# A change to a kernel

A Trainium2 kernel in Tile. Each change is traced through the code before it is run; then its result is given, and at the end why.

## The inputs

From the reference program:

~~~python
D_MODEL = 1024
BATCH = 1
SEQ = 256
DEPTH = 2
N_META = 16
HG_HEADS = 8
HG_DK = 128
HG_DV = D_MODEL // HG_HEADS
HG_DIM_K = HG_HEADS * HG_DK
HG_DIM_V = HG_HEADS * HG_DV
CHUNK = 16
PAD_FRONT = (-N_META) % CHUNK
CONV_DIM = D_MODEL
CONV_WIDTH = 31
D_FF = 2816
N_EXPERTS = 8
TOP_K = 2
D_FF_EXPERT = 3584
N_DENSE = (DEPTH + 1) // 2
N_MOE = DEPTH // 2
DN_ALPHA = (2 * DEPTH) ** 0.25
DN_BETA = (8 * DEPTH) ** -0.25
LN_EPS = 1e-5
RMS_EPS = 1e-6
OFF_Q = 0
OFF_F = OFF_Q + HG_DIM_K
OFF_I = OFF_F + HG_DIM_K
OFF_OG = OFF_I + HG_DIM_V
OFF_CV = OFF_OG + HG_DIM_V
OFF_CG = OFF_CV + CONV_DIM
OFF_GA = OFF_CG + CONV_DIM
OFF_GB = OFF_GA + D_MODEL
IN_COLS = OFF_GB + D_MODEL
kernel_name = "hgrn2_conformer_gated_moe_deepnorm"
~~~

The reference program's inputs, by name, type and shape:

~~~text
x: float32 [1, 256, 1024]
meta_tokens: float32 [16, 1024]
ln_in_g: float32 [1024]
ln_in_b: float32 [1024]
w_in: float32 [2, 1024, 8192]
lower_bounds: float32 [2, 1024]
hg_norm_g: float32 [2, 1024]
w_hg_out: float32 [2, 1024, 1024]
conv_w: float32 [2, 31, 1024]
conv_b: float32 [2, 1024]
conv_ln_g: float32 [2, 1024]
conv_ln_b: float32 [2, 1024]
w_conv_out: float32 [2, 1024, 1024]
w_out: float32 [2, 1024, 1024]
ln1_g: float32 [2, 1024]
ln1_b: float32 [2, 1024]
ffn_w_gate: float32 [1, 1024, 2816]
ffn_w_up: float32 [1, 1024, 2816]
ffn_w_down: float32 [1, 2816, 1024]
moe_router: float32 [1, 1024, 8]
moe_w_gate: float32 [1, 8, 1024, 3584]
moe_w_up: float32 [1, 8, 1024, 3584]
moe_w_down: float32 [1, 8, 3584, 1024]
ln2_g: float32 [2, 1024]
ln2_b: float32 [2, 1024]
~~~

## The kernel

This version passes the check below. Parts that the changes do not touch are left out, as marked.

~~~python
from contextlib import ExitStack
import concourse.bass as bass
import concourse.tile as tile
from concourse import mybir
from concourse.masks import make_identity
F32 = mybir.dt.float32
F32R = mybir.dt.float32r
I32 = mybir.dt.int32
U8 = mybir.dt.uint8
AF = mybir.ActivationFunctionType
ALU = mybir.AluOpType
AX = mybir.AxisListType
PSUM = bass.MemoryType.PSUM
P = 128
D = 1024
KB = D // P
NM = 16
S = 256
T = NM + S
NH = 8
TAPS = 31
PADL = TAPS - 1
FF = 2816
NE = 8
FFE = 3584
ALPHA = 4.0 ** 0.25
LN_EPS = 1e-5
RMS_EPS = 1e-6
HW = 302 * 4
CW = 256
CAP = 128
SLIM = 64
GR = 1024
RAW = 6
MID = 3
BP = (2, 3, 3, 4)
NF, NS = (0, 2), (1,)
TWO = 100
CUT = 768
WIDE = [0] * 21 + [1] * 21
# ... lines 41 to 46 stand in the diff
    return ap.bitcast(F32)
class Halves:
    def __init__(self, tiles):
        self.t = tiles
    def blk(self, b, lo=0, hi=None):
        t = self.t[b // 4]
        return t[:, b % 4, lo:t.shape[2] if hi is None else hi]
class Priced:
    def __init__(self, eng, owner):
        self.eng, self.owner = eng, owner
    def __getattr__(self, nm):
        f = getattr(self.eng, nm)
        def call(out, *a, **k):
            n = 1
            for d in out.shape[1:]:
                n *= d
            self.owner.t_dve += 0.1 + n / 960.0
            return f(out, *a, **k)
        return call
class Tables:
    SETS = {AF.Exp: "natural_log_exp_and_others", AF.Ln: "natural_log_exp_and_others",
            AF.Silu: "silu_and_others", AF.Tanh: "silu_and_others"}
    def __init__(self, eng):
        self.eng, self.now = eng, None
    def need(self, func):
        need = self.SETS.get(func, self.now)
        if need != self.now:
            self.now = need
            self.eng.preload_act_table_set(need)
    def activation(self, out, in_, func, **k):
        self.need(func)
        return self.eng.activation(out, in_, func, **k)
class Trunk:
    def __init__(self, ctx, tc, I, out, dbg=None):
        self.ctx, self.tc, self.nc, self.I, self.out = ctx, tc, tc.nc, I, out
# ... lines 82 to 84 left out
        self.rawp = pool("raw", RAW)
# ... lines 86 to 88 left out
        self.sp = pool("small", 2)
        self.dp = tc.tile_pool(name="mixer", bufs=1)
        self.mp = None
        self.ps = pool("psum", 3, space=PSUM)
# ... lines 93 to 108 left out
    def tmp(self, shape, dt=F32):
        return self.tp.tile(shape, dt, tag="tmp", name=self.name("tmp"))
    def mm(self, shape=(P, 512)):
        return self.ps.tile(list(shape), F32, tag="mm", name=self.name("mm"))
# ... lines 113 to 150 left out
    def dumph(self, name, hv, n, lo=None):
        if name in self.dbg:
            for i in range(2):
# ... lines 154 to 156 left out
                if lo is not None:
                    self.nc.vector.tensor_tensor(t, a, f32(lo.t[i]), op=ALU.add)
# ... lines 159 to 161 left out
    def split_half(self, hi, lo, src):
        self.A.activation(hi, src, AF.Copy, scale=0.5)
        self.V.scalar_tensor_tensor(lo, src, 0.5, f32(hi), op0=ALU.mult, op1=ALU.subtract)
    def split(self, hi, lo, src, eng=None):
        self.A.activation(hi, src, AF.Copy)
        (eng or self.V).tensor_tensor(lo, src, f32(hi), op=ALU.subtract)
    def plan(self):
        I = self.I
# ... lines 170 to 172 left out
        def rows(w, r0, r1, c0):
            for a in range(r0, r1, 4 * P):
                piece(w, a, min(a + 4 * P, r1), c0)
        def both(*units):
            for a in range(0, D, 4 * P):
                for w, c0 in units:
                    piece(w, a, a + 4 * P, c0)
        def layer(l):
            wi = I["w_in"][l]
            mat = {n: (wi, i * D) for i, n in enumerate(["Q", "F", "I", "OG", "CV", "CG", "GA", "GB"])}
            mat["CO"], mat["HO"], mat["WO"] = [(I[n][l], 0) for n in ("w_conv_out", "w_hg_out", "w_out")]
            at = lambda n, j: (mat[n][0], mat[n][1] + j * CW)
            pair = lambda j: [("CG", j), ("CV", j)]
            qfi = lambda a: [(n, j) for n in "FIQ" for j in (a, a + 1)]
            all4 = lambda *ns: [(n, j) for n in ns for j in range(4)]
            order = pair(0) + pair(1) + qfi(0) + pair(2) + pair(3) + qfi(2) + all4("OG", "GB", "CO", "GA", "HO", "WO")
            while order:
                if order[0] in (("CG", 0), ("CO", 0)):
                    both(at(*order.pop(0)), at(*order.pop(0)))
                else:
                    w, c = at(*order.pop(0))
                    rows(w, 0, D, c)
        layer(0)
        gate, up, wd = [I[n][0] for n in ("ffn_w_gate", "ffn_w_up", "ffn_w_down")]
        both((gate, 0), (up, 0))
        for j in range(1, FF // CW):
            rows(gate, 0, D, j * CW)
            rows(up, 0, D, j * CW)
        for c in range(4):
# ... lines 202 to 208 stand in the diff
    def load_ahead(self, upto):
        while len(self.loaded) < min(upto, len(self.units)):
            src = self.units[len(self.loaded)]
            src = src() if callable(src) else src
            t = self.rawp.tile([P, GR], F32, tag="raw", name=self.name("raw"))
            k, n = src.shape[1], src.shape[2]
            v = t[:, :k * n].rearrange("p (k n) -> p k n", k=k)
            self.nc.sync.dma_start(v, src)
            self.loaded.append((t, k, n))
    def prep(self, upto):
        while len(self.ready) < min(upto, len(self.units)):
            i = len(self.ready)
            self.load_ahead(i + 1 + RAW)
            t, k, n = self.loaded[i]
            self.loaded[i] = None
            hi = self.wp.tile([P, GR], F32R, tag="whi", name=self.name("whi"))
            lo = self.wp.tile([P, GR], F32R, tag="wlo", name=self.name("wlo"))
            m = k * n
            self.split(hi[:, :m], lo[:, :m], t[:, :m], self.nc.gpsimd if self.lo_pool(i) else self.V)
            self.ready.append([a[:, :m].rearrange("p (k n) -> p k n", k=k) for a in (hi, lo)])
    def lo_pool(self, i):
        if i >= DENSE:
            return i % POOLMOE == 1
        return i != 1 and i < 93 or 156 <= i < 244
    def take(self, n):
        i = self.used
        self.used += n
        self.prep(self.used)
        return [(hi[:, k, :], lo[:, k, :]) for hi, lo in self.ready[i:i + n] for k in range(hi.shape[1])]
    def gemm(self, x, lo, n, evac, psums=None, start=True, stop=True, kmap=None, kouter=False, before=None):
# ... lines 239 to 242 left out
        ps = psums or [self.mm((P, n)) for _ in range(2)]
        its = [(i, c) for i in range(k) for c in range(2)] if kouter else [(i, c) for c in range(2) for i in range(k)]
        for j, (i, c) in enumerate(its):
# ... lines 246 to 248 left out
            a = slice(c * P, (c + 1) * P)
# ... lines 250 to 256 left out
            if j % k == k - 1:
                self.prep(self.used + SPLIT - (3 if j < k else 2))
# ... lines 259 to 262 left out
    def gemm_both(self, x, n, evacs, other, before=None):
        nc = self.nc
        ps = [[f((P, n)) for _ in range(2)] for f in (self.mm, other)]
        for i in range(KB):
# ... lines 267 to 278 left out
            if i % 2:
                self.flush()
                self.prep(self.used + BP[i // 2])
# ... lines 282 to 287 left out
        nc, cp, I = self.nc, self.cp, self.I
# ... lines 289 to 295 left out
    def level_bits(self):
        nc, cp = self.nc, self.cp
        a, b = [self.tmp([P, P], I32) for _ in range(2)]
        nc.gpsimd.iota(a, pattern=[[1, P]], base=0, channel_multiplier=0)
        nc.gpsimd.iota(b, pattern=[[0, P]], base=0, channel_multiplier=1)
        x = self.tmp([P, P])
# ... lines 302 to 306 left out
    def level_masks(self):
# ... lines 308 to 311 left out
        for h in (1, 2, 4, 8, 16, 32, 64):
            if h in (4, 32):
                yield
            f = self.tmp([P, P])
            self.V.tensor_scalar(f, x, float(h), None, op0=ALU.is_ge)
            self.V.scalar_tensor_tensor(self.masks[h], x, float(2 * h), f, op0=ALU.is_ge, op1=ALU.is_lt)
    def params(self):
        nc, cp, I = self.nc, self.cp, self.I
        first = self.tmp([2 * KB, P])
        for i, nm in enumerate(("ln_in_g", "ln_in_b")):
# ... lines 322 to 343 left out
        def late():
# ... lines 345 to 347 left out
            for l, t in enumerate(taps):
# ... lines 349 to 352 left out
        self.params_late = late
# ... lines 354 to 357 left out
    def lower_bound(self):
# ... lines 359 to 361 left out
        t = self.tmp([P, 6, 8])
# ... lines 363 to 367 left out
        v.tensor_tensor(e0, a0, m, op=ALU.subtract)
        v.tensor_tensor(e1, a1, m, op=ALU.subtract)
        self.A.activation(t[:, 1:3, :], t[:, 1:3, :], AF.Exp)
        yield
        v.tensor_tensor(s, e0, e1, op=ALU.add)
# ... lines 373 to 375 left out
        v.tensor_tensor(self.lb, p0, p1, op=ALU.add)
        v.tensor_tensor(self.lb, self.lb, p0, op=ALU.subtract)
        v.tensor_scalar(self.omlb, self.lb, -1.0, 1.0, op0=ALU.mult, op1=ALU.add)
# ... lines 379 to 395 left out
        nc, I = self.nc, self.I
# ... lines 397 to 406 left out
    def input_norm(self, first):
# ... lines 408 to 418 left out
        nc.vector.tensor_scalar(last[:k], last[:k], mv[:k, 0:1], rs[:k], op0=ALU.subtract, op1=ALU.mult)
        nc.vector.tensor_scalar(t1, t1, mv1[:, 0:1], rs1, op0=ALU.subtract, op1=ALU.mult)
# ... lines 421 to 423 left out
        gb = self.tmp([P, 2 * KB])
        nc.vector.tensor_copy(gb, pt[:, :2 * KB])
        hi, lo = self.halves(T, F32R, "h_hi"), self.halves(T, F32R, "h_lo")
        late = []
        def block(b):
            if b == KB:
                late.pop()()
# ... lines 431 to 434 left out
            f = self.tmp([P, T])
            g, c = gb[:, b:b + 1], gb[:, KB + b:KB + b + 1]
            nc.vector.tensor_scalar(f, pt, g, c, op0=ALU.mult, op1=ALU.add)
            self.A.activation(hi.blk(b), f, AF.Copy)
            if late:
                late.pop()()
            late.append(lambda: self.V.tensor_tensor(lo.blk(b), f, f32(hi.blk(b)), op=ALU.subtract))
        return (hi, lo), block
    def norm_sums(self, s, r, first, eng=None):
# ... lines 444 to 448 left out
        else:
            q = self.tmp(list(r.shape))
            self.A.activation(q, r, AF.Square)
            eng = eng or self.V
            eng.tensor_tensor(s1, s1, r, op=ALU.add)
            eng.tensor_tensor(s2, s2, q, op=ALU.add)
# ... lines 455 to 457 left out
    def rstd(self, mu, e2, n):
        v = self.tmp([P, n])
        self.A.activation(v, mu, AF.Square)
        self.V.tensor_tensor(v, e2, v, op=ALU.subtract)
# ... lines 462 to 472 left out
    def post_norm(self, r, s, g, b):
# ... lines 474 to 476 left out
        q = self.tmp([P, T])
# ... lines 478 to 483 left out
        v = self.tmp([P, T])
        rs = self.tp.tile([P, T], F32, tag="rstd", name=self.name("rstd"), bufs=1)
        ahead = 4
        def shift(i):
            self.V.tensor_tensor(r.blk(i), r.blk(i), mu, op=ALU.subtract)
        self.A.activation(v, mu, AF.Square)
        shift(0)
        self.V.tensor_tensor(v, e2, v, op=ALU.subtract)
# ... lines 492 to 497 left out
        for i in range(KB):
            t = self.tmp([P, T])
            c = self.col(b, i)
            self.V.scalar_tensor_tensor(t, r.blk(i), self.col(g, i), rs, op0=ALU.mult, op1=ALU.mult)
            if i % 2:
                self.A.activation(t, t, AF.Identity, bias=c)
                self.A.activation(hi.blk(i), t, AF.Copy)
                nc.gpsimd.tensor_tensor(lo.blk(i), t, f32(hi.blk(i)), op=ALU.subtract)
            else:
                self.A.activation(hi.blk(i), t, AF.Identity, bias=c)
                low.append(lambda t=t, c=c, i=i: self.V.scalar_tensor_tensor(
                    lo.blk(i), t, c, f32(hi.blk(i)), op0=ALU.add, op1=ALU.subtract))
# ... lines 510 to 514 left out
    def residual(self, r, h, i):
        self.A.activation(r.blk(i), f32(h[0].blk(i)), AF.Copy, scale=ALPHA)
        self.V.scalar_tensor_tensor(r.blk(i), f32(h[1].blk(i)), ALPHA, r.blk(i), op0=ALU.mult, op1=ALU.add)
    def add_to(self, r, ps, b, s):
        x = r.blk(b)
        self.V.tensor_tensor(x, x, ps, op=ALU.add)
        if b < KB - 1:
            self.norm_sums(s, x, b == 0)
    def conv(self, l, u, ready, s, t0, n, out):
        nc = self.nc
        cw = self.cw[l]
        for j in range(4):
# ... lines 527 to 530 left out
            for tap in range(TAPS):
                for c in range(2):
# ... lines 533 to 535 left out
                    if tap == 0:
                        self.V.tensor_scalar(acc[c], src, w, self.col("conv_b", b, l), op0=ALU.mult, op1=ALU.add)
                    else:
                        self.V.scalar_tensor_tensor(acc[c], src, w, acc[c], op0=ALU.mult, op1=ALU.add)
# ... lines 540 to 554 left out
        for y in ys:
            self.V.tensor_tensor(y, y, mu, op=ALU.subtract)
# ... lines 557 to 560 left out
        for b, y in enumerate(ys):
            self.A.activation(y, y, AF.Silu, scale=self.col("conv_ln_g", b, l), bias=self.col("conv_ln_b", b, l))
            self.split(hi.blk(b), lo.blk(b), y, nc.gpsimd)
    def forget(self, l, j, f, k):
# ... lines 565 to 567 left out
        def evac(i, ps):
            if i == 0:
                t["e"], t["z"], t["ps"] = self.tmp([P, 2, T]), self.tmp([P, 2, T]), ps
# ... lines 571 to 578 left out
            V.scalar_tensor_tensor(e, z, 0.0, e, op0=ALU.min, op1=ALU.subtract)
            V.tensor_tensor(z, e, z, op=ALU.subtract)
            self.pend.append(lambda: gates(e, z))
        def gates(e, z):
            ff, kk = f[:, b0:b0 + 2, :], k[:, b0:b0 + 2, :]
            self.A.activation(ff, e, AF.Exp)
            self.A.activation(kk, z, AF.Exp)
            if l:
                for x in range(2):
                    b = 2 * j + x
                    lb, om = self.lb[:, b:b + 1], self.omlb[:, b:b + 1]
                    V.tensor_scalar(ff[:, x, :], ff[:, x, :], om, lb, op0=ALU.mult, op1=ALU.add)
                    self.A.activation(kk[:, x, :], kk[:, x, :], AF.Copy, scale=om)
# ... lines 592 to 601 left out
    def attention(self, hf, f, k, q):
        nc, V = self.nc, self.V
        H = slice(4 * hf, 4 * hf + 4)
# ... lines 605 to 609 left out
        def products(h):
            b = banks[h] = []
            n = P // 2 if h else P
            for w in [slice(0, P), slice(P, S)] + ([slice(S, T)] if h <= 8 else []):
                kw = w.stop - w.start
                m = n * kw // P
                if w.start == 0 or w.start == S or not h:
                    p = self.ca()
                    at = 0
                qw = later(q, w, h)
                d = p[:kw, at:at + 4 * m].rearrange("p (a n) -> p a n", a=4)
                for i in range(4):
                    nc.tensor.matmul(d[:, i, :], k[:, i, w], qw[:, i], start=True, stop=True)
                at += 4 * m
                b.append((d, w, kw))
                self.t_pe += 0.5 if h else 0.9
        def keep(h):
            m = self.masks[h]
            for (d, w, kw), dst in zip(banks.pop(h), (a0[:, :, 0:P], a1[:, :, 0:P], a2)):
                x = later(dst, slice(0, kw), h)
                mk = later(m[:kw, None, :kw], slice(0, kw), h)
                sh = list(x.shape)
                V.copy_predicated(x, mk.to_broadcast(sh), d.rearrange("p a (m h) -> p a m h", m=sh[2]))
        def join(h):
            def parts(x):
# ... lines 635 to 637 left out
                v = x[:, :, :S].rearrange("p a (m r h) -> p a m r h", r=2, h=h)
# ... lines 639 to 642 left out
            if h < P:
                V.tensor_tensor(qr, qr, fl.to_broadcast(list(qr.shape)), op=ALU.mult)
            V.tensor_tensor(kl, kl, fr.to_broadcast(list(kl.shape)), op=ALU.mult)
            if h < P:
                V.tensor_tensor(fr, fr, fl, op=ALU.mult)
        def products_128():
            p = banks[P] = self.ca((P, 4, P))
            for i in range(4):
                nc.tensor.matmul(p[:, i, :], k[:, i, :P], q[:, i, P:S], start=True, stop=True)
            self.t_pe += 0.9
        def products_256():
            p = banks[S] = self.ca((P, 2, 4, NM))
            for blk in range(2):
                for i in range(4):
                    nc.tensor.matmul(p[:, blk, i, :], k[:, i, blk * P:(blk + 1) * P], q[:, i, S:T], start=True, stop=True)
            self.t_pe += 0.7
        def keep_256():
            p = banks.pop(S)
            V.tensor_copy(a0[:, :, S:T], p[:, 0])
# ... lines 662 to 666 left out
        steps += [(lambda: join(P // 2), products_128, lambda: self.A.activation(a0[:, :, P:S], banks.pop(P), AF.Copy)),
# ... lines 668 to 678 left out
    def heads(self, l, sog, o, t0, n):
# ... lines 680 to 682 left out
        for hd in range(NH + 1):
            if prev:
                ph, pp, sq = prev
# ... lines 686 to 688 left out
            if hd < NH:
# ... lines 690 to 692 left out
                nc.tensor.matmul(p[:, S:T], self.v[:NM, 2, hd, :], self.att2[:, hd, :], start=False, stop=True)
                cur = hd, p
            self.t_pe += 1.3
            if prev:
                rs = self.tmp([P, n])
                self.A.activation(rs, ms, AF.Ln, bias=self.eps[:, 1:2], scale=float(D // P))
                self.A.activation(rs, rs, AF.Exp, scale=-0.5)
                f = self.tmp([P, n])
                V.scalar_tensor_tensor(f, pp[:, t0:T], self.col("hg_norm_g", ph, l), rs, op0=ALU.mult, op1=ALU.mult)
# ... lines 702 to 704 left out
            if cur:
                sq = self.tmp([P, n])
# ... lines 707 to 710 left out
    def mixer(self, l, h, before=None, residual=None):
# ... lines 712 to 723 left out
        def gate(i, ps, j):
            sg[j, i] = self.tmp([P, T])
            self.A.activation(sg[j, i], ps, AF.Tanh, scale=0.5)
        def value(i, ps, j):
            V.scalar_tensor_tensor(u.blk(2 * j + i, PADL, T + PADL), sg.pop((j, i)), 1.0, ps, op0=ALU.add, op1=ALU.mult)
            if i:
                ready.add(j)
# ... lines 731 to 773 left out
        def conv_out(i, ps, j):
            b = 2 * j + i
            V.scalar_tensor_tensor(m.blk(b), m.blk(b), 1.0, ps, op0=ALU.add, op1=ALU.mult)
# ... lines 777 to 793 left out
        def merge(i, ps, j):
            b = 2 * j + i
            f = self.tmp([P, n])
            V.scalar_tensor_tensor(f, ga.blk(b), 1.0, ps, op0=ALU.add, op1=ALU.mult)
            V.tensor_tensor(f, f, m.blk(b), op=ALU.add)
# ... lines 799 to 801 left out
        for j, f in enumerate(each(merge)):
# ... lines 803 to 814 left out
    def ffn(self, h):
# ... lines 816 to 821 left out
        def gate(i, ps, j):
            gs[j, i] = self.tmp([P, T])
            self.A.activation(gs[j, i], ps, AF.Silu)
        def up(i, ps, j):
            f = self.tmp([P, T])
# ... lines 827 to 847 left out
    def bcast_rows(self, *names):
        nc = self.nc
        self.gb = {}
        for nm in names:
            t = self.four(F32)
            nc.gpsimd.dma_start(t, self.I[nm][1:2, :].to_broadcast([P, D]))
            self.gb[nm] = t
    def spread_rows(self, *names):
        nc = self.nc
        self.gb = {}
        rows = self.tmp([2 * len(names), D // 2])
        for i, nm in enumerate(names):
            self.gb[nm] = self.four(F32)
            nc.sync.dma_start(rows[2 * i:2 * i + 2], self.I[nm][1].rearrange("(c n) -> c n", c=2))
        def part(r, dst):
            ps = self.ca((P, 512))
            one = self.ident[:2 * len(names), r:r + 1].to_broadcast([2 * len(names), P])
            nc.tensor.matmul(ps, one, rows, start=True, stop=True)
            self.pend.append(lambda: self.A.activation(dst, ps, AF.Copy))
        self.tasks += [lambda r=2 * i + c, dst=self.gb[nm][:, c * 512:(c + 1) * 512]: part(r, dst)
                       for i, nm in enumerate(names) for c in range(2)]
    def router_weights(self):
        nc, cp = self.nc, self.cp
        self.rw = cp.tile([P, 2, KB, NE], F32, name="rw")
        g1 = [self.cols[:, self.colix[nm] + KB:self.colix[nm] + 2 * KB] for nm in ("ln1_g", "ln1_b")]
        for i in range(2):
            self.V.tensor_tensor(self.rw[:, i], self.rt, g1[i][:, :, None].to_broadcast([P, KB, NE]), op=ALU.mult)
        part = cp.tile([P, 2, NE], F32, name="rwp")
        for i in range(2):
            self.V.tensor_reduce(part[:, i], self.rw[:, i].rearrange("p k e -> p e k"), axis=AX.X, op=ALU.add)
        self.rsum = cp.tile([P, 2, NE], F32, name="rws")
        def total():
            ps = self.ca((P, 2, NE))
# ... lines 881 to 883 left out
    def residual_tok(self, h, res):
        nc = self.nc
        res += [self.hs.tile([P, D], F32, tag="wide", name=self.name("res"), bufs=2) for _ in range(2)]
        for b in range(KB):
            f = self.tmp([P, S])
            nc.vector.tensor_tensor(f, f32(h[0].blk(b, NM, T)), f32(h[1].blk(b, NM, T)), op=ALU.add)
# ... lines 890 to 895 left out
    def out_proj1(self, mx, res):
        nc = self.nc
        st = self.cp.tile([P, 2, 4, 6], F32, name="st1")
        lt = self.st((NE, S))
        self.logit = self.cp.tile([P, 2, NE], F32, name="logit")
        def logits(j):
# ... lines 902 to 906 left out
            t = self.tmp([P, 2, S])
# ... lines 908 to 913 left out
        late = []
        for j in range(4):
# ... lines 916 to 926 left out
            for tt in range(2):
# ... lines 928 to 930 left out
                nc.vector.tensor_tensor(v, ps[tt], v, op=ALU.add)
                nc.vector.bn_stats(st[:, tt, j, :], v)
                if tt == 0:
                    self.flush()
                    if j:
                        late.append(logits(j - 1))
                elif late:
                    late.pop()()
            self.prep(self.used + SPLIT - 2)
# ... lines 940 to 949 left out
        lts = self.tmp([NE, S])
        nc.vector.tensor_copy(lts, lt)
        lp = self.st((P, 2, NE))
        for tt in range(2):
            nc.tensor.transpose(lp[:, tt, :], lts[:, tt * P:(tt + 1) * P], self.ident[:NE, :NE])
        for tt in range(2):
            lg = self.logit[:, tt]
            nc.vector.scalar_tensor_tensor(lg, lp[:, tt], rs[:, tt:tt + 1], self.rsum[:, 1], op0=ALU.mult, op1=ALU.add)
            nc.vector.scalar_tensor_tensor(lg, self.rsum[:, 0], nm[:, tt:tt + 1], lg, op0=ALU.mult, op1=ALU.add)
        for tt in range(2):
            self.A.activation(res[tt], res[tt], AF.Identity, scale=rs[:, tt:tt + 1], bias=nm[:, tt:tt + 1])
        affine = [lambda eng, tt, nm=nm, op=op: eng.tensor_tensor(res[tt], res[tt], self.gb[nm], op=op)
                  for nm, op in (("ln1_g", ALU.mult), ("ln1_b", ALU.add))]
        for f in affine:
            f(nc.gpsimd, 0)
        self.affine = [lambda f=f: f(nc.vector, 1) for f in affine]
        return res
    def moe_consts(self):
        nc, cp, I = self.nc, self.cp, self.I
        self.iota = cp.tile([P, 2 * P], F32, name="iota")
        nc.gpsimd.iota(self.iota, pattern=[[1, 2 * P]], base=0, channel_multiplier=0, allow_small_or_imprecise_dtypes=True)
        self.fold = cp.tile([P, SLIM], F32, name="fold")
        for i in range(2):
            nc.vector.tensor_copy(self.fold[i * SLIM:(i + 1) * SLIM], self.ident[i * SLIM:(i + 1) * SLIM, i * SLIM:(i + 1) * SLIM])
        self.count_all, self.count_before = [cp.tile([P, P], F32R, name=nm) for nm in ("count_all", "count_before")]
        t = self.tmp([P, P])
        nc.gpsimd.memset(t, 1.0)
        nc.gpsimd.tensor_copy(self.count_all, t)
        nc.gpsimd.affine_select(out=t, in_=t, compare_op=ALU.is_ge, fill=0.0, base=-1, pattern=[[1, P]],
                                channel_multiplier=-1)
        nc.gpsimd.tensor_copy(self.count_before, t)
        self.tie = cp.tile([P, NE, NE], F32, name="tie")
        nc.gpsimd.memset(self.tie, 1.0)
        nc.gpsimd.affine_select(out=self.tie, in_=self.tie, compare_op=ALU.is_ge, fill=0.0, base=-1,
                                pattern=[[1, NE], [-1, NE]], channel_multiplier=0)
        self.rt = cp.tile([P, KB, NE], F32, name="rt")
        nc.gpsimd.dma_start(self.rt, I["moe_router"][0].rearrange("(k p) e -> p k e", p=P))
    def rank(self, out, x):
        v = self.nc.vector
        n = x.shape[1]
        sh = [P, n, NE, NE]
        gt, eq = self.tmp(sh), self.tmp(sh)
        xj, xe = x[:, :, None, :].to_broadcast(sh), x[:, :, :, None].to_broadcast(sh)
        v.tensor_tensor(eq, xj, xe, op=ALU.is_equal)
        v.tensor_tensor(gt, xj, xe, op=ALU.is_gt)
        v.tensor_tensor(eq, eq, self.tie[:, None].to_broadcast(sh), op=ALU.mult)
        v.tensor_tensor(gt, gt, eq, op=ALU.add)
        v.tensor_reduce(out, gt, axis=AX.X, op=ALU.add)
    def route(self):
        nc, cp = self.nc, self.cp
        v = nc.vector
        small = lambda nm, sh, dt=F32: cp.tile(sh, dt, name=nm)
        lg, rk, sel = self.logit, small("rk", [P, 2, NE]), small("sel", [P, 2, NE], F32R)
# ... lines 1003 to 1045 stand in the diff
        mx, ex, sm = small("mx", [P, 2]), small("ex", [P, 2, NE]), small("sm", [P, 2])
        v.tensor_reduce(mx, lg, axis=AX.X, op=ALU.max)
        v.tensor_tensor(ex, lg, mx[:, :, None].to_broadcast([P, 2, NE]), op=ALU.subtract)
        self.A.activation(ex, ex, AF.Exp)
        self.gate = small("gatep", [P, 2, NE])
        def rest():
            v.tensor_tensor(ex, ex, sel, op=ALU.mult)
            v.tensor_reduce(sm, ex, axis=AX.X, op=ALU.add)
            v.reciprocal(sm, sm)
            v.tensor_tensor(ex, ex, sm[:, :, None].to_broadcast([P, 2, NE]), op=ALU.mult)
# ... lines 1056 to 1061 stand in the diff
        return self.expert[p]
# ... lines 1063 to 1069 stand in the diff
            else:
                src = I["moe_w_gate" if kind == "g" else "moe_w_up"][0, e, 2 * h * P:(2 * h + 2) * P, g * 512:(g + 1) * 512]
            return src.rearrange("e (k p) n -> p (e k) n", p=P)
        return [lambda a=(kind, p, g, h): piece(*a) for kind, p, g in seq for h in range(4)]
# ... lines 1074 to 1080 stand in the diff
            for g in range(G):
                seq += [("g", p, g), ("u", p, g)]
                if g:
                    seq.append(("d", p, g - 1))
                for _ in range(wide.pop(0) if wide else 0):
                    seq.append(extra.pop(0))
            seq.append(("d", p, G - 1))
        return seq
    def one_hot(self, ps, key, width):
        n = len(ps)
        oh = self.mp.tile([P, 2, n, width], F32R, tag="oh", name=self.name("oh"), bufs=3)
        sh = [P, n, width]
        for tt in range(2):
            self.nc.vector.tensor_tensor(oh[:, tt], self.iota[:, None, :width].to_broadcast(sh),
                                         key[:, tt, ps[0]:ps[-1] + 1, None].to_broadcast(sh), op=ALU.is_equal)
        return oh
    def gather_slim(self, ps, key, now=False):
        nc = self.nc
        n = len(ps)
        per = D // (n * P)
        xs, box = {}, {"left": KB}
        def slice_(k):
            def f():
                if k == 0:
                    box["oh"] = self.one_hot(ps, key, SLIM)
                if k % per == 0:
                    xs[k // per] = self.hs.tile([P, per, n, P], F32R, tag="hs", name=self.name("xg"))
                oh = box["oh"]
                pt = self.ca((P, n, 2, SLIM))
# ... lines 1110 to 1124 left out
        for i, p in enumerate(ps):
# ... lines 1126 to 1130 left out
        else:
            self.tasks += todo
    def gather(self, ps, key, width, now=False, first=None):
        nc = self.nc
        n = len(ps) * width
        per = D // width
        xs, box = {}, {"left": KB}
        def tiles():
            box["oh"] = self.one_hot(ps, key, width)
            for p in ps:
                for part in range(2):
                    for j in range(KB // per):
                        xs[p, part, j] = self.hs.tile([P, per, width], F32R, tag="hs", name=self.name("xg"))
        def slice_(kk, part):
            def f():
                if kk + part == 0:
                    tiles()
                    if first:
                        first()
                src, oh = self.parts[part], box["oh"]
                pt = self.ca((P, 2, len(ps), width))
                for i in range(2):
                    k = 2 * kk + i
                    for tt in range(2):
                        nc.tensor.matmul(pt[:, i], src[tt][:, k * P:(k + 1) * P], oh[:, tt], start=tt == 0, stop=tt == 1)
                def evac():
                    box["left"] -= 1
                    for i, p in enumerate(ps):
                        dst = xs[p, part, 2 * kk // per][:, 2 * kk % per:2 * kk % per + 2, :]
                        if part:
                            self.A.activation(dst, pt[:, :, i], AF.Copy)
                        else:
                            nc.vector.tensor_copy(dst, pt[:, :, i])
                self.pend.append(evac)
                if now:
                    self.flush()
                if first and 2 * kk + part < SPLIT:
                    self.prep(self.used + 2 * kk + part + 1)
            return f
        for i, p in enumerate(ps):
            self.x[p] = [[lambda k, part=part, p=p: xs[p, part, k // per][:, k % per, :] for part in range(2)], box, i]
        todo = [slice_(kk, part) for kk in range(4) for part in range(2)]
        if now:
            for f in todo:
                f()
        else:
            self.tasks += todo
    def moe_item(self, kind, p, g, wide, slim):
        nc = self.nc
        G = FFE // 512
        if kind == "d" and wide:
            self.y[p] = [[self.ca((P, 512)) for _ in range(2)], [self.mm((P, 512)) for _ in range(2)]]
        elif kind == "d" and g == 0:
            self.y[p] = [[self.st((P, 512)) for _ in range(2)]]
        while kind == "d" and (p, g) not in self.hid:
            self.flush()
            self.second()
        if kind != "d":
            x = self.x[p][0]
            banks = [self.mm((P, 512)) for _ in range(2 if wide else 1)]
        if kind == "d":
            f = self.hid.pop((p, g))
        near = kind == "d" and g == G - 2 and not wide
        for h in range(4):
            w = self.take(1)
            if kind == "d":
                whi, wlo = w[0]
                for j, y in enumerate(self.y[p]):
                    for c in range(2):
                        cc = slice(c * 512, (c + 1) * 512)
                        if slim:
                            nc.tensor.matmul(y[c], f[:, h], whi[:, cc], start=h + g == 0, stop=False)
                            nc.tensor.matmul(y[c], f[:, h], wlo[:, cc], start=False, stop=h == 3 and g == G - 1)
                            continue
                        a, b = [x[:, h, j * P:(j + 1) * P] for x in f]
                        first, last = h == 0 and (wide or g == 0), h == 3 and (wide or g == G - 1)
# ... lines 1207 to 1209 left out
            else:
                for j in range(4 if wide else 1):
                    for i, (whi, wlo) in enumerate(w):
                        first, last = h == 0 and i == 0, h == 3 and i == 1
                        if slim:
# ... lines 1215 to 1218 left out
                        if wide:
                            dst = banks[j // 2][:, (j % 2) * CW:(j % 2 + 1) * CW]
                            cc = slice(j * P, (j + 1) * P)
# ... lines 1222 to 1233 left out
            self.prep(self.used + SPLIT - 1)
        if slim and kind != "d":
            self.pend.append(lambda: self.fold_parts(kind, p, g, banks[0]))
        elif kind == "g":
            self.pend.append(lambda: self.silu(p, g, banks))
        elif kind == "u":
# ... lines 1240 to 1242 left out
        elif g == G - 1:
            self.pend.append(lambda: self.finish(p))
    def gain(self, p, g, ys):
        if g == 0:
            self.sum = [self.four(F32) for _ in ys]
        for s, y in zip(self.sum, ys):
            for c in range(2):
# ... lines 1250 to 1252 left out
                else:
                    self.nc.vector.tensor_tensor(w, w, y[c], op=ALU.add)
# ... lines 1255 to 1257 left out
    def silu(self, p, g, banks):
        t = self.four(F32) if len(banks) == 2 else self.tmp([P, 512])
        for i, b in enumerate(banks):
# ... lines 1261 to 1263 left out
        return self.mp.tile([P, D], dt, tag="four", name=self.name("four"), bufs=6)
    def times(self, p, g, banks, wide):
        nc = self.nc
        if wide:
            f = self.four(F32)
            for i, b in enumerate(banks):
# ... lines 1270 to 1275 left out
        else:
            f = self.tmp([P, 512])
# ... lines 1278 to 1289 left out
    def fold_parts(self, kind, p, g, bank):
        nc = self.nc
        t = self.tmp([P, 512])
        self.A.activation(t, bank, AF.Copy)
        if kind == "g":
# ... lines 1295 to 1297 left out
        def turn():
            pt = self.ca((P, 2, 4, SLIM))
            for j, x in enumerate((s, t)):
                for i in range(4):
                    nc.tensor.matmul(pt[:, j, i, :], x[:, i * P:(i + 1) * P], self.fold, start=True, stop=True)
            def act():
                a, f = self.tmp([P, 4, SLIM]), self.tmp([P, 4, SLIM])
                fs = self.tmp([P, 4, P], F32R)
                self.A.activation(a, pt[:, 0], AF.Silu)
                nc.vector.tensor_tensor(f, a, pt[:, 1], op=ALU.mult)
                self.split(fs[:, :, :SLIM], fs[:, :, SLIM:], f)
# ... lines 1309 to 1311 left out
    def turned(self, oh, i, m, keep=False):
        x = f32(oh[:, :, i])
        box = []
        if oh.shape[3] == SLIM:
            t = self.tmp([P, 2, 2, SLIM])
            self.nc.vector.tensor_copy(t, x[:, :, None, :].to_broadcast([P, 2, 2, SLIM]))
            x = t.rearrange("p t a s -> p t (a s)")
        def turn():
            box.append(self.four(F32R)[:, :m * 2 * P].rearrange("p (m t s) -> p m t s", m=m, t=2) if keep else
                       self.tmp([P, m, 2, P], F32R))
# ... lines 1322 to 1327 left out
    def turn_ahead(self, p):
        _, box, i = self.x[p]
        self.ot[p], turn = self.turned(box["oh"], i, 1, True)
        self.tasks.append(turn)
    def finish(self, p):
        nc = self.nc
        ys = self.y.pop(p)
        _, box, i = self.x[p]
        oh = box["oh"]
        width = oh.shape[3]
        parts = []
        for y in ys:
            yh, yl = [self.hs.tile([P, D], F32R, tag="hs", name=self.name("ys")) if self.y_hs or len(ys) == 2 else self.four(F32R)
                      for _ in range(2)]
            for c in range(2):
                w = slice(c * 512, (c + 1) * 512)
                self.split(yh[:, w], yl[:, w], y[c])
            parts.append((yh, yl))
        m = len(ys)
        if p in self.ot:
            ot, todo = self.ot.pop(p), []
        else:
            ot, turn = self.turned(oh, i, m)
            todo = [turn]
        def back(tt, c):
            def f():
                w = slice(c * 512, (c + 1) * 512)
                z = self.ca((P, 512))
                k = 0
                for j in range(m):
                    for part in parts[j]:
                        nc.tensor.matmul(z, ot[0][:, j, tt, :], part[:, w], start=k == 0, stop=k == 2 * m - 1)
                        k += 1
                a = self.acc[tt][:, w]
                self.pend.append(lambda: nc.vector.scalar_tensor_tensor(a, z, self.gate[:, tt, p:p + 1], a,
# ... lines 1363 to 1369 stand in the diff
            f()
    def moe_run(self, seq, start, ahead=0, wide=(), slim=()):
        for n, (kind, p, g) in enumerate(seq):
            if kind == "g" and (p, g) in start:
                start[p, g]()
            while self.x[p][1]["left"]:
                if self.pend:
                    self.flush()
                else:
                    self.tasks.pop(0)()
            self.moe_item(kind, p, g, p in wide, p in slim)
            self.second()
            for i in range(4 if n < ahead else 2 if len(self.tasks) > TWO else 1):
                if self.tasks:
                    if i:
                        self.flush()
                    self.tasks.pop(0)()
                    if n < ahead:
                        self.flush()
        while self.pend or self.pend2 or self.tasks:
            self.flush()
            self.second()
            if self.tasks:
                self.tasks.pop(0)()
    def moe(self, ht):
# ... lines 1395 to 1428 stand in the diff
                    for p in ps:
                        n = nc.values_load(self.count[0:1, p:p + 1], min_val=0, max_val=S)
                        inner.enter_context(self.tc.If(n > cap))
                        seq = self.moe_seq([p])
                        self.units += self.moe_units(seq)
                        if cap == CAP:
                            self.gather([p], key2, CAP, now=True)
                            self.moe_run(seq, {})
                        else:
                            self.gather_slim([p], key2, now=True)
                            self.moe_run(seq, {}, slim=[p])
            self.A.need(AF.Ln)
            self.last_stats(ht)
        with self.tc.manual_schedule():
            self.last_norm(ht)
    def last_stats(self, r):
        for tt in range(2):
            for c in range(2):
                self.nc.vector.bn_stats(self.stats[:, tt, c], r[tt][:, c * 512:(c + 1) * 512])
    def last_norm(self, r):
        nc, V = self.nc, self.nc.vector
        mv, rs, nm = self.moments
        g, b = self.gb["ln2_g"], self.gb["ln2_b"]
        for tt in range(2):
            V.bn_aggr(mv[:, tt], self.stats[:, tt, 0:2].rearrange("p c s -> p (c s)"))
        self.A.activation(rs, mv[:, :, 1], AF.Ln, bias=self.eps[:, 0:1])
        self.A.activation(rs, rs, AF.Exp, scale=-0.5)
        w, z = slice(0, CUT), slice(CUT, D)
        for tt in range(2):
            V.scalar_tensor_tensor(r[tt][:, w], r[tt][:, w], mv[:, tt, 0:1], g[:, w], op0=ALU.subtract, op1=ALU.mult)
            if tt == 0:
                V.scalar_tensor_tensor(nm, mv[:, :, 0], -1.0, rs, op0=ALU.mult, op1=ALU.mult)
        for tt in range(2):
            self.A.activation(r[tt][:, z], r[tt][:, z], AF.Identity, scale=rs[:, tt:tt + 1], bias=nm[:, tt:tt + 1])
            nc.gpsimd.tensor_tensor(r[tt][:, z], r[tt][:, z], g[:, z], op=ALU.mult)
            nc.gpsimd.tensor_tensor(r[tt][:, z], r[tt][:, z], b[:, z], op=ALU.add)
            V.scalar_tensor_tensor(r[tt][:, w], r[tt][:, w], rs[:, tt:tt + 1], b[:, w], op0=ALU.mult, op1=ALU.add)
# ... lines 1466 to 1477 left out
    def run(self):
# ... lines 1479 to 1485 left out
        with self.tc.manual_schedule():
# ... lines 1487 to 1489 left out
            self.load_ahead(RAW)
# ... lines 1491 to 1513 left out
        self.mp = self.ctx.enter_context(self.tc.tile_pool(name="moe", bufs=2))
        with self.tc.manual_schedule():
            self.bcast_rows("ln1_g", "ln1_b")
            ht = self.out_proj1(mx, res)
        for tt in range(2):
            self.dump(f"h3_{tt}", ht[tt])
        self.moe(ht)
def trunk(tc, I, out, dbg=None):
# ... lines 1522 to 1526 left out
def kernel(**inputs):
# ... lines 1528 to 1532 left out
    for name in _INS:
        a = np.ascontiguousarray(inputs[name])
        arrays[f"in_{name}_dram"] = a
        aps[name] = nc.dram_tensor(f"in_{name}_dram", a.shape, mybir.dt.from_np(a.dtype), kind="ExternalInput").ap()
    out = nc.dram_tensor("out_0_dram", (1, S, D), F32, kind="ExternalOutput").ap()
# ... lines 1538 to 1541 left out
~~~

## The check

Each version is built for the chip and then run in the instruction-level simulator with its race detector on. The run must end, and the outputs must be finite and agree with the reference within bounds. A version can fail by a data race, a semaphore race, a deadlock, NaN or inf, wrong values, a read of memory that it has not written, or a refusal by the build. The simulator fills memory that was never written with NaN and refuses most reads of bytes that still belong to an earlier tile. Tile gives a tile its slot at its first write; tiles of one tag take their slots in the order in which the code first writes them, while other ready work may be reordered; a deadlock over slots is found when the kernel is built.

## Change 1, to the kernel above

~~~diff
--- before.py
+++ after.py
@@ -41,6 +41,7 @@
 POOLMOE = 4
 DENSE = 244
 SPLIT = 6
+FIRST = NE - 1
 VECS = ["lower_bounds", "hg_norm_g", "conv_b", "conv_ln_g", "conv_ln_b",
         "ln1_g", "ln1_b", "ln2_g", "ln2_b"]
 def f32(ap):
@@ -202,7 +203,7 @@
             for a, b in ((0, 8), (8, 16), (16, 22)):
                 rows(wd, a * P, b * P, c * CW)
         layer(1)
-        self.units = u
+        self.units = u + self.moe_units(self.moe_seq([0]))
         self.loaded = []
         self.ready = []
         self.used = 0
@@ -1003,43 +1004,48 @@
         self.rank(rk, lg)
         v.tensor_scalar(sel, rk, 1.5, None, op0=ALU.is_lt)
         nt, pp = self.st((P, 1, NE)), self.ca((P, 2, NE))
-        nc.tensor.matmul(nt[:, 0], self.count_all, sel[:, 0, :], start=True, stop=False)
-        nc.tensor.matmul(nt[:, 0], self.count_all, sel[:, 1, :], start=False, stop=True)
         nc.tensor.matmul(pp[:, 0, :], self.count_before, sel[:, 0, :], start=True, stop=True)
         nc.tensor.matmul(pp[:, 1, :], self.count_all, sel[:, 0, :], start=True, stop=False)
         nc.tensor.matmul(pp[:, 1, :], self.count_before, sel[:, 1, :], start=False, stop=True)
+        nc.tensor.matmul(nt[:, 0], self.count_all, sel[:, 0, :], start=True, stop=False)
+        nc.tensor.matmul(nt[:, 0], self.count_all, sel[:, 1, :], start=False, stop=True)
         self.affine[0]()
-        cnt, er = small("cnt", [P, 1, NE]), small("er", [P, 1, NE])
-        v.tensor_copy(cnt, nt)
-        self.rank(er, cnt)
+        key, self.key = small("key", [P, 2, NE]), small("keyp", [P, 2, NE])
+        v.scalar_tensor_tensor(key, pp, 1.0, f32(sel), op0=ALU.add, op1=ALU.mult)
+        v.tensor_scalar(key, key, -1.0, None, op0=ALU.add)
+        self.affine[1]()
+        cnt = small("cnt", [P, 1, NE])
         at = small("at", [P, NE, NE])
-        v.tensor_tensor(at, er.to_broadcast([P, NE, NE]), self.iota[:, :NE, None].to_broadcast([P, NE, NE]), op=ALU.is_equal)
         def sorted_by_count(out, x):
             n = x.shape[1]
             t = self.tmp([P, n, NE, NE])
             v.tensor_tensor(t, at[:, None].to_broadcast([P, n, NE, NE]), x[:, :, None, :].to_broadcast([P, n, NE, NE]),
                             op=ALU.mult)
             v.tensor_reduce(out, t, axis=AX.X, op=ALU.add)
-        ei, n = small("ei", [P, 2, NE]), small("ein", [P, 2, NE], I32)
-        sorted_by_count(ei[:, 0:1], self.iota[:, None, :NE])
-        v.tensor_copy(n[:, 0], ei[:, 0])
-        self.index, self.expert = n[:, 0], {}
-        self.affine[1]()
-        key, self.key = small("key", [P, 2, NE]), small("keyp", [P, 2, NE])
-        v.scalar_tensor_tensor(key, pp, 1.0, f32(sel), op0=ALU.add, op1=ALU.mult)
-        v.tensor_scalar(key, key, -1.0, None, op0=ALU.add)
-        sorted_by_count(self.key, key)
-        self.prep_moe = lambda: [self.gates(lg, f32(sel), sorted_by_count), lambda: self.overflow(ei[:, 1])]
-        sorted_by_count(ei[:, 1:2], cnt)
-        v.tensor_copy(n[:, 1], ei[:, 1])
-        self.count = n[:, 1]
+        def order():
+            by, er = small("by", [P, 1, NE]), small("er", [P, 1, NE])
+            v.tensor_copy(cnt, nt)
+            v.tensor_copy(by, cnt)
+            v.memset(by[:, :, FIRST:FIRST + 1], 2.0 * S)
+            self.rank(er, by)
+            v.tensor_tensor(at, er.to_broadcast([P, NE, NE]), self.iota[:, :NE, None].to_broadcast([P, NE, NE]), op=ALU.is_equal)
+            ei, n = small("ei", [P, 2, NE]), small("ein", [P, 2, NE], I32)
+            sorted_by_count(ei[:, 0:1], self.iota[:, None, :NE])
+            sorted_by_count(ei[:, 1:2], cnt)
+            v.tensor_copy(n, ei)
+            self.index, self.expert, self.count = n[:, 0], {}, n[:, 1]
+            sorted_by_count(self.key, key)
+            self.overflow(ei[:, 1])
+        self.late = [order, self.gates(lg, f32(sel), sorted_by_count)]
+        return key[:, :, FIRST:FIRST + 1]
     def overflow(self, count):
         v = self.nc.vector
-        t = self.tmp([P, 2])
+        t = self.tmp([P, 3])
         self.over = self.cp.tile([P, 1], I32, name="over")
-        for j, (p, cap) in enumerate(((1, CAP), (4, SLIM))):
+        for j, (p, cap) in enumerate(((0, CAP), (2, CAP), (4, SLIM))):
             v.tensor_scalar(t[:, j:j + 1], count[:, p:p + 1], -float(cap), 0.0, op0=ALU.add, op1=ALU.max)
-        v.tensor_tensor(self.over, t[:, 0:1], t[:, 1:2], op=ALU.add)
+        v.tensor_tensor(t[:, 0:1], t[:, 0:1], t[:, 1:2], op=ALU.add)
+        v.tensor_tensor(self.over, t[:, 0:1], t[:, 2:3], op=ALU.add)
     def gates(self, lg, sel, sorted_by_count):
         nc, v = self.nc, self.nc.vector
         small = lambda nm, sh: self.cp.tile(sh, F32, name=nm)
@@ -1056,6 +1062,8 @@
             sorted_by_count(self.gate, ex)
         return rest
     def expert_of(self, p):
+        if p == 0:
+            return FIRST
         if p not in self.expert:
             self.expert[p] = self.nc.values_load(self.index[0:1, p:p + 1], engines=[mybir.EngineType.SP],
                                                  min_val=0, max_val=NE - 1)
@@ -1063,7 +1071,8 @@
     def moe_units(self, seq):
         I = self.I
         def piece(kind, p, g, h):
-            e = bass.ds(self.expert_of(p), 1)
+            e = self.expert_of(p)
+            e = bass.ds(e, 1) if p else slice(e, e + 1)
             if kind == "d":
                 r = (4 * g + h) * P
                 src = I["moe_w_down"][0, e, r:r + P, :]
@@ -1074,7 +1083,7 @@
     @staticmethod
     def moe_seq(positions, wide=()):
         G = FFE // 512
-        extra = [(kind, 0, g) for g in range(G) for kind in "gud"]
+        extra = [(kind, 1, g) for g in range(G) for kind in "gud"]
         wide = list(wide)
         seq = []
         for p in positions:
@@ -1363,7 +1372,7 @@
                                                                         op0=ALU.mult, op1=ALU.add))
             return f
         work = todo + [back(tt, c) for c in range(2) for tt in range(2)]
-        self.tasks = self.tasks + work if p == 0 else work + self.tasks
+        self.tasks = self.tasks + work if p == 1 else work + self.tasks
     def second(self):
         late, self.pend2 = self.pend2, []
         for f in late:
@@ -1395,34 +1404,32 @@
         nc = self.nc
         self.x, self.y, self.hid, self.sg, self.tasks, self.pend2, self.acc = {}, {}, {}, {}, [], [], ht
         with self.tc.manual_schedule():
-            self.route()
+            key = self.route()
             slim = range(4, NE)
-            seq = self.moe_seq([1, 2, 3, 4, 5, 6, 7], WIDE)
-            self.units += self.moe_units(seq)
-            self.load_ahead(self.used + RAW)
+            seq = self.moe_seq([0, 2, 3, 4, 5, 6, 7], WIDE)
             hh, hl = [[self.hs.tile([P, D], F32R, tag="hs", name=self.name("hp")) for _ in range(2)] for _ in range(2)]
             self.split(hh[0], hl[0], ht[0], nc.gpsimd)
             self.A.activation(hh[1], ht[1], AF.Copy)
             self.parts = hh, hl
-            self.gather([1, 2], self.key, CAP, True, lambda: nc.vector.tensor_tensor(hl[1], ht[1], f32(hh[1]), op=ALU.subtract))
-            late = self.prep_moe()
+            self.gather([0], key, CAP, True, lambda: nc.vector.tensor_tensor(hl[1], ht[1], f32(hh[1]), op=ALU.subtract))
             self.prep(self.used + SPLIT)
             for tt in range(2):
                 nc.gpsimd.tensor_scalar(ht[tt], ht[tt], ALPHA, None, op0=ALU.mult)
             self.ot, self.y_hs = {}, False
-            self.tasks += late
-            self.moe_run(seq, {(1, 2): lambda: self.gather([3], self.key, CAP),
+            self.units += self.moe_units(seq[21:])
+            self.tasks += self.late
+            self.moe_run(seq, {(0, 2): lambda: self.gather([2, 3], self.key, CAP),
                                (3, 0): lambda: self.gather_slim(slim, self.key),
-                               (3, 3): lambda: self.gather([0], self.key, 2 * CAP),
+                               (3, 3): lambda: self.gather([1], self.key, 2 * CAP),
                                (7, 1): lambda: self.spread_rows("ln2_g", "ln2_b"),
-                               (7, 4): lambda: self.turn_ahead(7)}, 2, [0], slim)
+                               (7, 4): lambda: self.turn_ahead(7)}, 2, [1], slim)
             self.A.need(AF.Ln)
             self.last_stats(ht)
         self.sum, self.sg, self.x, self.y = None, {}, {}, {}
         over = nc.values_load(self.over[0:1, 0:1], min_val=0, max_val=S)
         with self.tc.If(over > 0):
             key2 = self.cp.tile([P, 2, NE], F32, name="key2")
-            for ps, cap in (((1, 2), CAP), ((4, 5, 6), SLIM)):
+            for ps, cap in (((0, 2, 3), CAP), ((4, 5, 6, 7), SLIM)):
                 self.y_hs = cap == SLIM
                 nc.vector.tensor_scalar(key2, self.key, -float(cap), None, op0=ALU.add)
                 with ExitStack() as inner:
~~~

### Trace

1. Hunks in order.
- `FIRST = NE - 1` is the new constant 7.
- `self.units = u + self.moe_units(self.moe_seq([0]))` puts 84 lazy expert pieces after the dense list. It touches tags raw, whi and wlo earlier than before.
- `route` reorders the matmuls on `nt` (st bank) and `pp` (ca bank), writes `key` first, moves the ranking into `order()`, adds the tile `by`, and returns `key[:, :, 7:8]`.
- `overflow` has three columns.
- `expert_of` and `piece` give a static expert for p == 0.
- `moe_seq` and `finish` make position 1 the wide one.
- `moe` gathers `[0]`, then `[2, 3]`, then the slim ones, then `[1]`. The fallback lists become (0, 2, 3) and (4, 5, 6, 7).

2. Does the unit list stay aligned with the sequence? A layer is 11 matrices × 4 column groups × 2 pieces = 88. The FFN is 11 × 2 × 2 + 4 × 6 = 68. The total is 88 + 68 + 88 = 244, which equals `DENSE`. `moe_seq([0])` gives 7 × (g, u) + 7 d = 21 items, or 84 units, numbered 244 to 327. In `moe_seq([0, 2, ...], WIDE)` the first 21 `wide` entries are 0, and they cover the seven g's of positions 0, 2 and 3. Its first 21 items are therefore exactly position 0, and `seq[21:]` continues at unit 328. The 21 ones then fall on positions 4, 5 and 6, which uses up all 21 extras.

3. Is the static slice legal? `slice(7, 8)` on the expert axis leaves [1, 256, 512] for gate/up and [1, 128, 1024] for down. `"e (k p) n -> p (e k) n"` makes [128, 2, 512] and [128, 1, 1024], both 1024 columns = `GR`. No register is needed while the units are built in `plan`.

4. Can `expert_of(2)` run before `self.index` exists? After item 0, `used` = 248, `prep(253)` was called, and `load_ahead` reached about 259, below 328. `order` is the first of `self.late`, popped in the same trip (`n < ahead`). Unit 328 is loaded many trips later. `self.key` is first used at (0, 2), which is n = 5, after `order`. Both reads follow their writers.

5. Does running ahead during layer 1 overfill whi/wlo? `out_proj1` ends each j with `prep(self.used + SPLIT - 2)`, four ahead. For middle j's that already happened with dense units; only the last ones were clipped at 244. The gather then asks for `used + 1 .. used + 6`, followed by `prep(used + SPLIT)`, the same depth as before. The dropped `load_ahead(self.used + RAW)` is covered by `load_ahead(i + 1 + RAW)` inside `prep`. The pool's buffer count is left out, but the depth is not greater.

6. `nt` now lives until `order`, after the first gather and item 0. Does anything claim st meanwhile? The gather uses `self.ca`, gate/up items use `self.mm`, and the next `self.st` is at ("d", 0, 0), n = 4. `order` has been issued by then. `pp` is read by the `key` instruction before the gather. In `pp`, the `start=True` of slot 1 clears bits only after slot 0's single matmul has written its result; the Trainium skill's PSUM page says bits are cleared, not data.

7. The `order` arithmetic. `by` is a full copy of `cnt`, then column 7 gets 512, above any count (at most 256), so expert 7 ranks 0. `at[pos, e] = (er[e] == pos)` is a permutation. `ei` rows 0 and 1 are both written before `tensor_copy(n, ei)`. Counts come from `cnt`, not `by`, so the 512 never reaches `self.count` or the 0..S bound. All of these run on VectorE through tracked tiles, as does the memset following the copy. `gates` is now traced inside `route`; its `rest` needs `at`, and runs second in `late`.

8. The one-hot for the first gather: `key[:, tt, 0:1, None]` on the [P, 2, 1] view selects expert 7. Unselected tokens hold −1 and match no iota value. The column agrees with position 0 of the sorted key.

9. hs and oh slots. Before: 4 parts + 4 (x1, x2) + 2 (x3 at (1, 2)) = 10 live. After: 4 + 2 (x0) + 4 (x2, x3 at (0, 2)) = 10. The slim four and wide four come at the same places. oh needs three, then the fourth, for `[1]` at (3, 3), reuses the one of position 0, which finished long before.

10. Do the widths cover the counts? Position 1 has 256 slots. Positions 0, 2 and 3 have 128 plus another 128 in the fallback. Position 4 is fourth among seven, so at most 512/4 = 128 = 64 + 64. `over` tests columns 0, 2 and 4; position 3 cannot exceed 2, nor 5 to 7 exceed 4. All three columns of `t` are written.

11. The fallback's control flow: `inner.enter_context(self.tc.If(n > cap))` stands inside `for p in ps` under one `ExitStack`, so the conditions nest. For (4, 5, 6, 7) the counts descend and nesting is sound. For (0, 2, 3), position 0 is fixed as expert 7 and is not ordered against position 2. With expert 7 at 100 and position 2 at 140, `over` is 12, the outer If enters, the If on position 0 is false, and positions 2 and 3 are skipped. Twelve tokens would lose that expert: finite wrong values.

12. Does that happen on the checked data? It needs two experts other than 7 above 128 tokens of 256, with a mean of 64, while expert 7 is at or below 128. The drawn counts are not printed. The main path is built for a second-largest expert within 128, with the If as a rare branch, so the condition appears unlikely but is not closed.

13. `finish` with `p == 1` appends the wide position's work, matching `wide = [1]`. SP registers hold the experts of positions 1 to 7, one fewer than before. The fallback adds count loads for two more positions, with nesting depth four instead of three; the register limit is not printed.

14. Weighing. No race, slot cycle or unwritten read was found. The riskiest new access is the deferred read of `nt` and the late writing of `self.index`, closed by `self.tasks += self.late` with four tasks allowed in trip 0. The one real defect is the nested If over an unsorted position 0, dependent on data. The forecast is a pass on the drawn inputs; failing that, wrong values.

Verdict before the run: it passes the check (chance of passing: 77 in 100).

### Result

The version deadlocked.

~~~text
DeadlockException: Deadlock detected!
Tile four4367_21909 (needed by I-20729, BassTileConditionalBlock from kernel.py::1430) is waiting for a slot of tag 'four' of pool 'moe' (bufs=6); only 2 of that tag's slots are held (by four3776_19757, four3777_19759), but this control-flow block can't start until as many are free as its body uses.
If the tiles on a line above must be live at the same time, raise bufs= for their tag or give some of them another tag.
  line 1545, in kernel: with tile.TileContext(nc) as tc:
~~~

## Trying a fix

Line 1430 is `with self.tc.If(over > 0)`. It cannot start: tag 'four' has 6 slots, two are held by four3776 and four3777, likely the `spread_rows` tiles that `last_norm` still reads, so 4 are free. A fallback position at `CAP` runs with `self.y_hs` false, so `finish` takes `yh` and `yl` from `self.four`. The old list (1, 2) made 4 such tiles; `((0, 2, 3), CAP)` makes 6, and the change set this off. The block likely counts all tiles of its nested bodies. `SLIM` positions take them from hs, where adding position 7 likewise raises the count from 9 to 12 tiles. This repair keeps every block within the old demand. Sending all to hs would move the pressure to an unprinted count, so the outer If is split by groups. This also ends the nesting of positions 2 and 3 under unsorted position 0, the defect of step 11.

~~~diff
--- before.py
+++ after.py
@@ -1428,7 +1428,7 @@
         self.sum, self.sg, self.x, self.y = None, {}, {}, {}
         over = nc.values_load(self.over[0:1, 0:1], min_val=0, max_val=S)
-        with self.tc.If(over > 0):
-            key2 = self.cp.tile([P, 2, NE], F32, name="key2")
-            for ps, cap in (((0, 2, 3), CAP), ((4, 5, 6, 7), SLIM)):
+        for ps, cap in (((0,), CAP), ((2, 3), CAP), ((4, 5, 6), SLIM), ((7,), SLIM)):
+            with self.tc.If(over > 0):
+                key2 = self.cp.tile([P, 2, NE], F32, tag="key2", name=self.name("key2"))
                 self.y_hs = cap == SLIM
                 nc.vector.tensor_scalar(key2, self.key, -float(cap), None, op0=ALU.add)
@@ -1445,6 +1445,6 @@
                             self.gather_slim([p], key2, now=True)
                             self.moe_run(seq, {}, slim=[p])
-            self.A.need(AF.Ln)
-            self.last_stats(ht)
+                self.A.need(AF.Ln)
+                self.last_stats(ht)
         with self.tc.manual_schedule():
             self.last_norm(ht)
~~~

The four blocks use 2, 4, 0 and 0 tiles of tag 'four', against 4 free, and no block has more positions of either width than the passing kernel had. `key2` is made and written inside each block, in one shared slot; table state and `last_stats` are settled in each block. The remaining risks are reusing `over` across four Ifs, register life, and a fault after the deadlock that the build had not reached. These leave a pass likely, not sure. Chance of passing: 77 in 100.

The patched version passed the check.

The pass confirms that splitting the outer If removes the slot deadlock, and the patch cures the fault; it was not run on a chip. It does not prove that the block counts every tile of its nested bodies. The change's work is kept. Given up is the single outer block: `over` is tested four times, and each block repeats `self.last_stats(ht)`. No other printed place needs mending.

## Why change 1 failed

The message gives the deciding rule for tag `four` here: this control-flow block can't start until as many of that tag's slots are free as its body uses. The slots held here belong to tiles that are read after the block, so waiting cannot free them. The passing kernel was protected only by its shorter `CAP` list, `(1, 2)`, whose four tiles fitted exactly into the slots left. These counts take the allocations that are printed; parts of `silu` and `times`, which the body also calls, are left out.

On a chip. The build stops while the instructions are being ordered, so no program exists and nothing reaches a chip.

The trace in hindsight. Step 9 went wrong by omission. It counted hs and oh slots for the main path only, and no step counted tag `four`, though `bufs=6` is printed. Steps 10 to 13 looked at the longer fallback list for widths, nesting and registers, and gave its added positions no slots. Step 14 is false for the same reason: a slot deadlock was there to be found, so the nested If was not "the one real defect".

Step 11's defect stood in the failing version beside the deadlock. The patched version mends it: position 0 has a block of its own, and the Ifs that still nest, over (2, 3) and (4, 5, 6), run in order of falling count. The pass does not show that the drawn inputs reach that case.

To carry over. When a list that drives the body of a runtime `If` gains an entry, add up each tag's tiles over the whole body, but no more than `bufs` (the passing kernel's fallback makes five `oh` tiles with `bufs=3`), and compare with the slots left free by the tiles that the body does not use and that are still held for reads after the block. Include allocations reached through helpers such as `finish`, and flags such as `y_hs` that choose the tag.
